# A change to a kernel

A Trainium2 kernel in Tile for eight cores. Each change is traced through the code before it is run; then its result is given, and at the end why.

## The inputs

From the reference program:

~~~python
D_MODEL = 1024
BATCH = 1
SEQ = 512
DEPTH = 1
GRID_W = 64
CTX_LEN = 256
HEAD_DIM = 64
NA_WIDTH = D_MODEL // 2
NA_HEADS = NA_WIDTH // HEAD_DIM
NA_ROWS = 8
NA_COLS = 16
CONV_CH = D_MODEL // 4
CONV_K = 3
FOURIER_WIDTH = D_MODEL - NA_WIDTH - CONV_CH
FOURIER_GROUPS = 4
FOURIER_GROUP_DIM = FOURIER_WIDTH // FOURIER_GROUPS
IN_WIDTH = 3 * NA_WIDTH + 3 * CONV_CH + FOURIER_WIDTH
N_EXPERTS = 16
CAPACITY_FACTOR = 2
EXPERT_HIDDEN = 256 * (-(-8 * D_MODEL // (3 * 256)))
N_MOD = 6
RMS_EPS = 1e-6
NEG_INF = -1e30
kernel_name = 'hybrid_na_conv_fourier_ec_block'
_drawn_inputs = setup_float32
def setup_float32(seed: int = 0) -> dict:
    key = jax.random.key(0)
    ks = jax.random.split(key, 20)
    d = D_MODEL
    nrm = lambda k, shape, s: jax.random.normal(k, shape, jnp.float32) * s
    return {
        'x': nrm(ks[0], (BATCH, SEQ, d), 1.0),
        'c': nrm(ks[1], (BATCH, d), 1.0),
        'ctx': nrm(ks[2], (BATCH, CTX_LEN, d), 1.0),
        'c_ctx': nrm(ks[3], (d,), 1.0),
        'w_mod': nrm(ks[4], (DEPTH, d, N_MOD * d), 0.5 * d ** -0.5),
        'b_mod': nrm(ks[5], (DEPTH, N_MOD * d), 0.02),
        'g_pre_mix': 1.0 + nrm(ks[6], (DEPTH, d), 0.05),
        'g_post_mix': 1.0 + nrm(ks[7], (DEPTH, d), 0.05),
        'g_pre_ffn': 1.0 + nrm(ks[8], (DEPTH, d), 0.05),
        'g_post_ffn': 1.0 + nrm(ks[9], (DEPTH, d), 0.05),
        'w_in': nrm(ks[10], (DEPTH, d, IN_WIDTH), d ** -0.5),
        'rpb': nrm(ks[11], (DEPTH, NA_HEADS, 2 * NA_ROWS - 1, 2 * NA_COLS - 1), 0.1),
        'conv_w': nrm(ks[12], (DEPTH, CONV_K, CONV_CH), CONV_K ** -0.5),
        'g_mix_out': 1.0 + nrm(ks[13], (DEPTH, d), 0.05),
        'w_out': nrm(ks[14], (DEPTH, d, d), d ** -0.5),
        'w_router': nrm(ks[15], (DEPTH, d, N_EXPERTS), d ** -0.5),
        'w_gate': nrm(ks[16], (DEPTH, N_EXPERTS, d, EXPERT_HIDDEN), d ** -0.5),
        'w_up': nrm(ks[17], (DEPTH, N_EXPERTS, d, EXPERT_HIDDEN), d ** -0.5),
        'w_down': nrm(ks[18], (DEPTH, N_EXPERTS, EXPERT_HIDDEN, d), EXPERT_HIDDEN ** -0.5),
    }
def setup_float32(seed=0):
    import zlib
    import numpy as np
    out = dict(_drawn_inputs(seed))
    spreads = {}
    factors = {'g_post_ffn': 3.803, 'rpb': 2.994}
    for name, (base, spread) in spreads.items():
        noise = np.random.default_rng([zlib.crc32(name.encode()), seed]).standard_normal(out[name].shape)
        drawn = base * np.exp(spread * noise) if base else spread * noise
        out[name] = jnp.asarray(drawn.astype(out[name].dtype))
    for name, factor in factors.items():
        out[name] = (out[name] * factor).astype(out[name].dtype)
    return out
def setup_inputs():
    return {k: jnp.asarray(v).astype(jnp.bfloat16) for k, v in setup_float32(0).items()}
~~~

## The kernel

This version passes the check below.

~~~python
import numpy as np
import concourse.bass as bass
from concourse import mybir
BF = mybir.dt.bfloat16
F32 = mybir.dt.float32
ALU = mybir.AluOpType
ACTF = mybir.ActivationFunctionType
AX = mybir.AxisListType
EPS = 1e-6
TINY = 1e-37
def input_shard_spec():
    a = ("core_a", "core_b", "hbm")
    return {
        "w_mod": (None, None, a),
        "w_gate": (None, a, None, None),
        "w_up": (None, a, None, None),
        "w_down": (None, a, None, None),
        "rpb": (None, a, None, None),
        "conv_w": (None, None, a),
    }
def _constants():
    p = np.arange(128)
    t2, ul, ur = np.meshgrid(np.arange(4), np.arange(16), np.arange(8), indexing="ij")
    t = (4 * (ur * 16 + ul) + t2).reshape(-1)
    ang = 2 * np.pi * ((p[:, None] * t[None, :]) % 512) / 512
    cf = np.concatenate([np.cos(ang), -np.sin(ang)], axis=1).astype(np.float32)
    c = np.arange(64)
    a2 = 2 * np.pi * ((c[:, None] * c[None, :]) % 64) / 64
    s = 1.0 / np.sqrt(32768.0)
    dft = np.stack(
        [np.concatenate([np.cos(a2)[:, h * 32:(h + 1) * 32], np.sin(a2)[:, h * 32:(h + 1) * 32]], axis=1) * s for h in range(2)]
    ).astype(np.float32)
    cl = p // 8
    j = np.arange(32)
    ckr = j - 8
    mask = np.zeros((128, 3, 32, 8), np.float32)
    for v, c0 in enumerate((0, 16, 48)):
        cq = c0 + cl
        cs = np.clip(cq - 8, 0, 48)
        ck = c0 + ckr
        ok = (ck[None, :] >= cs[:, None]) & (ck[None, :] < cs[:, None] + 16) & (ck[None, :] >= 0) & (ck[None, :] < 64)
        mask[:, v] = np.where(ok, 0.0, -1e30)[:, :, None]
    r = p % 8
    ohr = np.zeros((15, 8, 128), np.float32)
    for rk in range(8):
        ohr[rk - r + 7, rk, p] = 1.0
    return cf, dft, mask.reshape(128, 768), ohr.reshape(15, 1024)
def kernel(tc, ins, outs):
    import ml_dtypes
    nc = tc.nc
    V, A, T, G, SP = nc.vector, nc.scalar, nc.tensor, nc.gpsimd, nc.sync
    cf, dft, mask, ohr = _constants()
    cf_d = nc.inline_tensor(cf, name="cf_const")
    dft_d = nc.inline_tensor(dft, name="dft_const")
    mask_d = nc.inline_tensor(mask.astype(ml_dtypes.bfloat16), name="mask_const")
    ohr_d = nc.inline_tensor(ohr.astype(ml_dtypes.bfloat16), name="ohr_const")
    pid = nc.partition_id()
    groups = [list(range(8))]
    def bc(ap, shape):
        return ap.to_broadcast(shape)
    from contextlib import ExitStack
    es = ExitStack()
    with es:
        ARENA = 54 * 1024
        NS = 37
        TOP = 15
        RING = es.enter_context(tc.sbuf_pool(name="ring", bufs=1))
        AR = es.enter_context(tc.sbuf_pool(name="arena", bufs=1))
        PS = es.enter_context(tc.psum_pool(name="ps", bufs=1))
        placed = {False: [], True: []}
        def al(name, shape, dt, a, b, top=False):
            size = int(np.prod(shape[1:])) * (4 if dt == F32 else 2)
            size = -(-size // 32) * 32
            off = 0
            for o, s in sorted((o, s) for o, s, pa, pb in placed[top] if not (pb < a or b < pa)):
                if o - off >= size:
                    break
                off = max(off, o + s)
            assert off + size <= (TOP * 4096 if top else ARENA), (name, off + size)
            placed[top].append((off, size, a, b))
            if top:
                return RING.tile(list(shape), dt, name=name, tag=name, offset=NS * 4096 - off - size)
            return AR.tile(list(shape), dt, name=name, tag=name, offset=off)
        def ps(shape=(128, 512), dt=F32, acc=False):
            return PS.tile(list(shape), dt, name="ps", tag="acc" if acc else "ps", bufs=1 if acc else 7)
        END = 99
        bar = tc.no_sync_barrier
        def warm(n, src):
            p_ = ps()
            for _ in range(n):
                T.matmul(p_[:], idb[:], src, start=True, stop=True)
            bar()
        idf = al("idf", [128, 128], F32, 0, END)
        idb = al("idb", [128, 128], BF, 0, END)
        ones = al("ones", [128, 128], F32, 0, END)
        gmat = al("gmat", [128, 128], F32, 0, 6)
        epsc = al("epsc", [128, 1], F32, 0, END)
        dmy = al("dmy", [128, 1], F32, 0, END)
        io64 = al("io64", [64, 64], F32, 0, END)
        vec = al("vec", [128, 104], F32, 0, 6)
        vecc = al("vecc", [128, 16], F32, 0, 6)
        modall = al("modall", [128, 8, 12], F32, 0, 6)
        YR = al("YR", [128, 8, 64], F32, 0, 5.2)
        G1 = al("G1", [128, 8], F32, 0, END)
        A2 = al("A2", [128, 8], F32, 0, END)
        SH2 = al("SH2", [128, 8], F32, 0, END)
        G2 = al("G2", [128, 8], F32, 0, END)
        x1 = al("x1", [128, 8, 64], F32, 0, END)
        GA = al("GA", [128, 8], F32, 0, 6)
        two = al("two", [128, 1], F32, 0, 6)
        wrf = al("wrf", [128, 8, 16], F32, 0, 6)
        vst0 = al("vst0", [16, 128], BF, 0, 0, top=True)
        vstA = al("vstA", [56, 128], BF, 0, 1, top=True)
        vstB = al("vstB", [35, 128], BF, 0, 3)
        wmod = al("wmod", [128, 8, 768], BF, 0, 0, top=True)
        rpbs = al("rpbs", [15, 31], BF, 0, 0, top=True)
        ohrs = al("ohrs", [15, 8, 128], BF, 0, 0, top=True)
        dsel = al("dsel", [128, 16 * 136], BF, 0, 3.4, top=True)
        msk = al("msk", [128, 3, 256], BF, 0, 3.4, top=True)
        xr = al("xr", [128, 6, 1024], BF, 0, 2, top=True)
        w = al("w", [128, 8, 352], BF, 0, 2, top=True)
        cfs = al("cfs", [128, 1024], F32, 0, 4)
        dfts = al("dfts", [64, 64], F32, 0, 4)
        wrb = al("wrb", [128, 8, 16], BF, 0, 4)
        V.memset(vstB[:], 0.0)
        rows = lambda src: src.rearrange("(t p) -> t p", p=128)
        wmv = ins["w_mod"][0].rearrange("(t p) f -> p t f", p=128)
        G.memset(idf[:], 0.0)
        G.affine_select(out=idf[:], in_=idf[:], compare_op=ALU.not_equal, fill=1.0, base=0, pattern=[[-1, 128]], channel_multiplier=1)
        bar()
        first_exchange = ExitStack()
        cc = first_exchange.enter_context(tc.collective(replica_groups=groups, shared_outs=[modall[:], YR[:]], sems=2))
        A.dma_start(out=vst0[0:8, :], in_=rows(ins["c"][0]))
        A.dma_start(out=vst0[8:16, :], in_=rows(ins["c_ctx"]))
        bar()
        A.dma_start(out=wmod[:, 0:4], in_=wmv[:, 0:4])
        A.dma_start(out=wmod[:, 4:8], in_=wmv[:, 4:8])
        bar()
        A.dma_start(out=xr[:, 0:4, :], in_=ins["x"][0].rearrange("(i p) d -> p i d", p=128))
        SP.dma_start(out=rpbs[:], in_=ins["rpb"][0, 0])
        SP.dma_start(out=ohrs[:], in_=ohr_d[:, :].rearrange("d (k p) -> d k p", k=8))
        SP.dma_start(out=vstA[0:48, :], in_=rows(ins["b_mod"][0]))
        SP.dma_start(out=vstA[48:56, :], in_=rows(ins["g_pre_mix"][0]))
        win = ins["w_in"][0].rearrange("(t p) f -> p t f", p=128)
        for g in range(2):
            SP.dma_start(out=w[:, :, 64 * g:64 * g + 64], in_=win[:, :, bass.ds(pid * 64 + 512 * g, 64)])
        for i, nm in enumerate(("g_post_mix", "g_pre_ffn", "g_post_ffn")):
            G.dma_start(out=vstB[8 * i:8 * i + 8, :], in_=rows(ins[nm][0]))
        gm = ins["g_mix_out"][0]
        G.dma_start(out=vstB[24:32, 0:64], in_=gm[0:512].rearrange("(r p) -> r p", p=64))
        G.dma_start(out=vstB[24:32, 64:96], in_=gm[512:768].rearrange("(r p) -> r p", p=32))
        G.dma_start(out=vstB[24:32, 96:128], in_=gm[768:1024].rearrange("(r p) -> r p", p=32))
        G.dma_start(out=vstB[32:35, 0:32], in_=ins["conv_w"][0])
        V.memset(epsc[:], EPS)
        A.activation(dmy[:], epsc[:], ACTF.Exp)
        V.tensor_copy(idb[:], idf[:])
        V.memset(ones[:], 1.0 / 1024)
        V.memset(two[:], 2.0 / 1024)
        V.memset(gmat[:], 0.0)
        V.memset(gmat[0:64, 0:64], 1.0 / 512)
        V.memset(gmat[64:96, 64:96], 1.0 / 256)
        V.memset(gmat[96:128, 96:128], 1.0 / 256)
        V.memset(dsel[:], 0.0)
        G.tensor_copy(dsel[:].rearrange("p (c x) -> p c x", x=136)[:, :, 0:8], idb[:].rearrange("p (c i) -> p c i", i=8))
        G.iota(io64[:], pattern=[[1, 64]], base=0, channel_multiplier=0, allow_small_or_imprecise_dtypes=True)
        natrow = al("natrow", [128, 512], F32, 0, 5.3)
        natc = al("natc", [128, 8], F32, 0, 5.3)
        G.iota(natrow[:].rearrange("p (c r) -> p c r", r=8), pattern=[[1, 64], [64, 8]], base=0, channel_multiplier=0, allow_small_or_imprecise_dtypes=True)
        G.iota(natc[:], pattern=[[8, 8]], base=0, channel_multiplier=0, allow_small_or_imprecise_dtypes=True)
        eT = al("eT", [128, 8, 48], BF, 0, 3.4, top=True)
        V.memset(eT[:], 0.0)
        bar()
        pvt = ps((128, 16), BF)
        T.transpose(pvt[:], vst0[:], idb[0:16, 0:16])
        V.tensor_copy(vecc[:], pvt[:])
        ex = al("ex", [128, 16], F32, 0, 0)
        A.activation(ex[:], vecc[:], ACTF.Exp, scale=-1.0)
        V.tensor_scalar(ex[:], ex[:], 1.0, None, ALU.add)
        V.reciprocal(ex[:], ex[:])
        sil = al("sil", [128, 16], F32, 0, 0)
        V.tensor_tensor(sil[:], vecc[:], ex[:], ALU.mult)
        s4 = al("s4", [128, 8, 4], BF, 0, 0)
        sv = sil[:].rearrange("p (c t) -> p t c", c=2)
        V.tensor_copy(s4[:, :, 0:2], sv)
        V.tensor_tensor(s4[:, :, 2:4], sv, s4[:, :, 0:2], ALU.subtract)
        A.activation(dmy[:], ex[:, 0:1], ACTF.Sqrt, scale=0.0, bias=epsc[:])
        bar()
        pm = ps((128, 6, 4))
        for k in range(8):
            for b in range(6):
                T.matmul(
                    pm[:, b, :], wmod[:, k, b * 128:(b + 1) * 128], s4[:, k, :],
                    start=(k == 0 and b == 0), stop=(k == 7 and b == 5))
        pms = al("pms", [128, 6, 4], F32, 0, 0)
        V.tensor_copy(pms[:], pm[:])
        modl = al("modl", [128, 6, 2], F32, 0, 1)
        V.tensor_tensor(modl[:], pms[:, :, 0:2], pms[:, :, 2:4], ALU.add)
        bar()
        inc = cc.remote_dma_broadcast_einops(
            modall[:], modl[:].rearrange("p b c -> p (b c)"), remote_sem=cc.sems[0], repeat="R p f -> S p R f")
        bar()
        pe_ = ps((128, 8, 31))
        for rk in range(8):
            T.matmul(pe_[:, rk, :], ohrs[:, rk, :], rpbs[:], start=True, stop=True)
        modi = V.tensor_copy(eT[:, :, 8:39], pe_[:])
        bar()
        Y = al("Y", [128, 512], F32, 3, 5)
        first = SP.dma_start(out=w[:, :, 128:192], in_=win[:, :, bass.ds(pid * 64 + 1024, 64)])
        SP.dma_start(out=w[:, :, 192:256], in_=win[:, :, bass.ds((pid // 2) * 64 + 2304, 64)])
        for g in range(3):
            SP.dma_start(out=w[:, :, 256 + 32 * g:288 + 32 * g], in_=win[:, :, bass.ds(pid * 32 + 1536 + 256 * g, 32)])
        tc.add_manual_dep(
            first.ins, modi.ins.name,
            mybir.DependencyInfo(mybir.DependencyClass.Sync, mybir.DependencyReason.DATA),
            reason="the exchange of the modulation goes first",
        )
        SP.dma_start(out=xr[:, 4:6, :], in_=ins["ctx"][0].rearrange("(i p) d -> p i d", p=128))
        SP.dma_start(out=msk[:], in_=mask_d[:, :].rearrange("p (v f) -> p v f", v=3))
        SP.dma_start(out=dfts[:], in_=dft_d[bass.ds(pid % 2, 1), :, :].rearrange("a p f -> (a p) f"))
        SP.dma_start(out=wrb[:], in_=ins["w_router"][0].rearrange("(t p) e -> p t e", p=128))
        cfd = SP.dma_start(out=cfs[:], in_=cf_d[:, :])
        stream = [cfd]
        def wdma(out, in_):
            d = SP.dma_start(out=out, in_=in_)
            if len(stream) >= 3:
                tc.add_manual_dep(
                    d.ins, stream[-3].ins.name,
                    mybir.DependencyInfo(mybir.DependencyClass.Sync, mybir.DependencyReason.DATA),
                    reason="bounded depth of the weight stream",
                )
            stream.append(d)
        nslot = [0]
        def slot(shape, n=1):
            i = nslot[0]
            nslot[0] += n
            return RING.tile(shape, BF, name=f"wt{i}", tag=f"wt{i}", offset=(i % NS) * 4096)
        wov = ins["w_out"][0]
        wo = slot([128, 8, 1024], 4)
        SP.dma_start(out=wo[0:64], in_=wov[0:512].rearrange("(r p) d -> p r d", p=64))
        wdma(wo[64:96], wov[512:768].rearrange("(r p) d -> p r d", p=32))
        wdma(wo[96:128], wov[768:1024].rearrange("(r p) d -> p r d", p=32))
        NC = 11
        gt, ut, dt_, db = {}, {}, {}, {}
        jobs = []
        def load(store, key, shape, part, view):
            def job():
                t = slot(shape)
                wdma(t[:] if part is None else t[:, :part, :], view)
                store[key] = t
            jobs.append(job)
        def pump(upto):
            while jobs and nslot[0] < upto:
                jobs.pop(0)()
        def stream_expert(e):
            gv = ins["w_gate"][0, e].rearrange("(t p) f -> p t f", p=128)
            uv = ins["w_up"][0, e].rearrange("(t p) f -> p t f", p=128)
            dv = ins["w_down"][0, e].rearrange("(t p) d -> p t d", p=128)
            for ci in range(NC):
                j = 256 * ci
                for store, view in ((gt, gv), (ut, uv)):
                    load(store, (e, ci), [128, 8, 256], None, view[:, :, j:j + 256])
                if e == 0:
                    load(dt_, ci, [128, 2, 1024], None, dv[:, 2 * ci:2 * ci + 2, :])
            if e == 1:
                for cb in range(4):
                    for f0 in range(0, 22, 8):
                        f1 = min(22, f0 + 8)
                        load(db, (cb, f0 // 8), [128, 8, 256], f1 - f0, dv[:, f0:f1, cb * 256:cb * 256 + 256])
        stream_expert(0)
        stream_expert(1)
        pump(NS - TOP)
        with first_exchange:
            cc.wait_inc(cc.sems[0], inc, acquire=[modall[:]])
            pbb = ps((128, 32, 8), acc=True)
            def shift(cl):
                s = 15 - cl
                T.matmul(
                    pbb[:], dsel[:, cl * 128:cl * 128 + 128], eT[:, :, s:s + 32].rearrange("p r j -> p j r"),
                    start=(cl == 0), stop=(cl == 15))
            for cl in range(9):
                shift(cl)
            bar()
            BB = al("BB", [128, 3, 256], BF, 0, 4)
            xT = al("xT", [128, 8, 512], BF, 1, 3.4, top=True)
            cT = al("cT", [128, 8, 256], BF, 1, 3.1, top=True)
            junk = al("junk", [128, 1024], BF, 1, 2, top=True)
            for k in range(8):
                pt = ps((128, 512), BF)
                for i in range(4):
                    T.transpose(pt[:, i * 128:(i + 1) * 128], xr[:, i, k * 128:(k + 1) * 128], idb[:])
                (A.copy if k % 2 else V.tensor_copy)(xT[:, k, :].rearrange("p (c r) -> p r c", r=8), pt[:].rearrange("p (r c) -> p r c", r=8))
            bar()
            pvt = ps((128, 56), BF)
            T.transpose(pvt[:], vstA[:], idb[0:56, 0:56])
            V.tensor_copy(vec[:, 0:56], pvt[:])
            bmod, gpre = vec[:, 0:48], vec[:, 48:56]
            bar()
            mod = al("mod", [128, 48, 2], F32, 1, 4)
            V.tensor_tensor(
                mod[:], modall[:].rearrange("p r (b c) -> p (r b) c", c=2),
                bc(bmod.unsqueeze(2), [128, 48, 2]), ALU.add)
            a1 = al("a1", [128, 2, 8], F32, 1, 2, top=True)
            for c in range(2):
                V.scalar_tensor_tensor(a1[:, c, :], mod[:, 8:16, c], 1.0, gpre, ALU.add, ALU.mult)
            bar()
            wh = al("wh", [128, 8, 352], BF, 1, 3.4, top=True)
            wl = al("wl", [128, 8, 352], BF, 1, 3.4, top=True)
            wch = al("wch", [128, 8, 128], BF, 1, 3.1, top=True)
            wcl = al("wcl", [128, 8, 128], BF, 1, 3.1, top=True)
            for c0, c1 in ((0, 192), (192, 352)):
                for k in range(8):
                    A.activation(wh[:, k, c0:c1], w[:, k, c0:c1], ACTF.Copy, scale=a1[:, 0, k:k + 1])
                    V.scalar_tensor_tensor(
                        wl[:, k, c0:c1], w[:, k, c0:c1], a1[:, 0, k:k + 1], wh[:, k, c0:c1], ALU.mult, ALU.subtract)
                    if c0 == 0:
                        G.tensor_scalar(wch[:, k, :], w[:, k, 64:192], a1[:, 1, k:k + 1], None, ALU.mult)
                bar()
            for k in range(0, 8, 2):
                pt = ps((128, 2, 256), BF)
                for kk in range(2):
                    for i in range(2):
                        T.transpose(pt[:, kk, i * 128:(i + 1) * 128], xr[:, 4 + i, (k + kk) * 128:(k + kk + 1) * 128], idb[:])
                V.tensor_copy(cT[:, k:k + 2, :], pt[:])
            bar()
            ss = al("ss", [128, 6], F32, 1, 2, top=True)
            rs = al("rs", [128, 6], F32, 1, 2, top=True)
            R = al("R", [128, 768], F32, 1, 3.4, top=True)
            junk2 = al("junk2", [128, 1024], BF, 1, 2, top=True)
            for i in range(5):
                A.activation(junk[:], xr[:, i, :], ACTF.Square, accum_out=ss[:, i:i + 1])
            for k in range(8):
                V.scalar_tensor_tensor(wcl[:, k, :], w[:, k, 64:192], a1[:, 1, k:k + 1], wch[:, k, :], ALU.mult, ALU.subtract)
            for i in range(5, 6):
                V.scalar_tensor_tensor(junk2[:], xr[:, i, :], 1.0, xr[:, i, :], ALU.mult, ALU.mult, accum_out=ss[:, i:i + 1])
            bar()
            shl = al("shl", [128, 8, 2, 2], BF, 1, 2, top=True)
            V.tensor_copy(shl[:, :, :, 0], mod[:, 0:8, :])
            V.tensor_tensor(shl[:, :, :, 1], mod[:, 0:8, :], shl[:, :, :, 0], ALU.subtract)
            A.activation(rs[:], ss[:], ACTF.Sqrt, bias=epsc[:], scale=1.0 / 1024)
            bar()
            A.activation(dmy[:], ss[:, 0:1], ACTF.Exp, scale=0.0)
            bar()
            cols = ((0, 128, 0), (128, 256, 0), (256, 352, 0), (64, 192, 1))
            pg = {}
            def project(gi):
                c0, c1, which = cols[gi]
                n = c1 - c0
                pp = ps((128, 256 if which else 512))
                hi, lo, src = (wch, wcl, cT) if which else (wh, wl, xT)
                o0 = 0 if which else c0
                for k in range(8):
                    T.matmul(pp[0:n, :], hi[:, k, o0:o0 + n], src[:, k, :], start=(k == 0), stop=False)
                    T.matmul(pp[0:n, :], lo[:, k, o0:o0 + n], src[:, k, :], start=False, stop=(k == 7))
                pg[gi] = pp
                bar()
            tA = al("tA", [128, 512], F32, 3, 3.1, top=True)
            tD = al("tD", [128, 256], F32, 3.1, 3.2, top=True)
            tB = al("tB", [128, 512], F32, 3.2, 3.3, top=True)
            tC = al("tC", [96, 512], F32, 3.4, 4, top=True)
            qT = al("qT", [64, 512], F32, 3, 4, top=True)
            kT = al("kT", [64, 640], F32, 3, 4, top=True)
            kcT = al("kcT", [64, 256], F32, 3, 4)
            vT = al("vT", [64, 640], F32, 3, 4, top=True)
            vcT = al("vcT", [64, 256], F32, 3, 4)
            fT = al("fT", [64, 512], F32, 3, 4, top=True)
            project(0)
            project(1)
            project(3)
            for t in (kT, vT):
                G.memset(t[:, 0:64], 0.0)
                G.memset(t[:, 576:640], 0.0)
            for cl in range(9, 16):
                shift(cl)
            bar()
            rsi = al("rsi", [128, 6], F32, 1, 3, top=True)
            V.reciprocal(rsi[:], rs[:])
            pr = ps()
            for i in range(4):
                T.matmul(pr[:, i * 128:(i + 1) * 128], bc(rsi[:, i:i + 1], [128, 128]), idf[:], start=True, stop=True)
            A.copy(R[:, 0:512].rearrange("p (c r) -> p r c", r=8), pr[:].rearrange("p (r c) -> p r c", r=8))
            pr2 = ps((128, 256))
            for i in range(2):
                T.matmul(pr2[:, i * 128:(i + 1) * 128], bc(rsi[:, 4 + i:5 + i], [128, 128]), idf[:], start=True, stop=True)
            A.copy(R[:, 512:768], pr2[:])
            bar()
            pb = ps((128, 4, 2))
            bias = al("bias", [128, 4], F32, 2, 4)
            for gi, (c0, c1, which) in enumerate(cols):
                for k in range(8):
                    T.matmul(pb[0:c1 - c0, gi, :], w[:, k, c0:c1], shl[:, k, which, :], start=(k == 0), stop=(k == 7))
            for gi, (c0, c1, which) in enumerate(cols):
                n = c1 - c0
                V.tensor_reduce(bias[0:n, gi:gi + 1], pb[0:n, gi, :], AX.X, ALU.add)
            bar()
            project(2)
            V.tensor_tensor(tA[:], pg[0][:], R[:, 0:512], ALU.mult)
            A.activation(kT[:, 64:576], tA[64:128, :], ACTF.Identity, bias=bias[64:128, 0:1])
            V.tensor_scalar(qT[:], tA[0:64, :], bias[0:64, 0:1], 0.125, ALU.add, ALU.mult)
            V.tensor_tensor(tD[:], pg[3][:], R[:, 512:768], ALU.mult)
            V.tensor_scalar(kcT[:], tD[0:64, :], bias[0:64, 3:4], None, ALU.add)
            A.activation(vcT[:], tD[64:128, :], ACTF.Identity, bias=bias[64:128, 3:4])
            V.tensor_tensor(tB[:], pg[1][:], R[:, 0:512], ALU.mult)
            V.tensor_scalar(vT[:, 64:576], tB[0:64, :], bias[0:64, 1:2], None, ALU.add)
            A.activation(
                fT[:].rearrange("p (r c) -> p c r", r=8), tB[64:128, :].rearrange("p (c r) -> p c r", r=8),
                ACTF.Identity, bias=bias[64:128, 1:2])
            bar()
            V.tensor_tensor(
                BB[:], bc(pbb[:].rearrange("p j r -> p (j r)").unsqueeze(1), [128, 3, 256]), msk[:], ALU.add)
            V.tensor_tensor(tC[:], pg[2][0:96, :], R[0:96, 0:512], ALU.mult)
            xm = al("xm", [128, 8, 64], BF, 3, END)
            G.tensor_copy(xm[:], xT[:, :, bass.ds(pid * 64, 64)])
            G.tensor_copy(wrf[:], wrb[:])
            pvt = ps((128, 35), BF)
            T.transpose(pvt[:], vstB[:], idb[0:35, 0:35])
            V.tensor_copy(vec[:, 56:91], pvt[:])
            gpost, gpf, gpo = (vec[:, 56 + 8 * i:64 + 8 * i] for i in range(3))
            gmx = vec[:, 80:88]
            cw = vec[0:32, 88:91]
            bar()
            pS = []
            def score(b):
                p_ = ps()
                T.matmul(p_[:, 0:256], qT[:, b * 128:(b + 1) * 128], kT[:, b * 128:b * 128 + 256], start=True, stop=False)
                T.matmul(p_[:, 0:256], idb[:], BB[:, (0, 1, 1, 2)[b], :], start=False, stop=True)
                T.matmul(p_[:, 256:512], qT[:, b * 128:(b + 1) * 128], kcT[:], start=True, stop=True)
                pS.append(p_)
                bar()
            score(0)
            score(1)
            pv = ps((128, 7, 64))
            for jx in range(5):
                T.transpose(pv[:, jx, :], vT[:, jx * 128:(jx + 1) * 128], idf[0:64, 0:64])
            for jx in range(2):
                T.transpose(pv[:, 5 + jx, :], vcT[:, jx * 128:(jx + 1) * 128], idf[0:64, 0:64])
            bar()
            score(2)
            score(3)
            pd = ps((128, 4, 64))
            for a in range(4):
                T.matmul(pd[:, a, :], fT[:, a * 128:(a + 1) * 128], dfts[:], start=True, stop=True)
            bar()
            bgS = al("bgS", [32, 512], F32, 3.6, 4, top=True)
            cgS = al("cgS", [32, 512], F32, 3.6, 4, top=True)
            uS = al("uS", [32, 512], F32, 3.6, 4, top=True)
            zp = al("zp", [32, 514], F32, 3.6, 4, top=True)
            A.activation(cgS[:], tC[32:64, :], ACTF.Identity, bias=bias[32:64, 2:3])
            A.activation(uS[:], tC[64:96, :], ACTF.Identity, bias=bias[64:96, 2:3])
            G.memset(zp[:, 0:1], 0.0)
            G.memset(zp[:, 513:514], 0.0)
            G.tensor_tensor(
                zp[:, 1:513].rearrange("p (r c) -> p c r", r=8), cgS[:].rearrange("p (c r) -> p c r", r=8),
                uS[:].rearrange("p (c r) -> p c r", r=8), ALU.mult)
            G.tensor_scalar(bgS[:], tC[0:32, :], bias[0:32, 2:3], None, ALU.add)
            vk = al("vk", [128, 7, 64], F32, 3.4, 4)
            sS, mx, sm = [], [], []
            for b in range(4):
                mx.append(al(f"mx{b}", [128, 1], F32, 3, 4))
                sm.append(al(f"sm{b}", [128, 1], F32, 3, 4))
                sS.append(al(f"sS{b}", [128, 512], F32, 3.3, 4, top=True))
            def top(b):
                V.tensor_reduce(mx[b][:], pS[b][:], AX.X, ALU.max, negate=True)
                A.activation(sS[b][:], pS[b][:], ACTF.Exp, bias=mx[b][:], accum_out=sm[b][:])
                bar()
            def norm(b):
                V.reciprocal(sm[b][:], sm[b][:])
                V.tensor_scalar(sS[b][:], sS[b][:], sm[b][:], None, ALU.mult)
                bar()
            pna = ps((64, 512), acc=True)
            sTs = [al(f"sT{b}", [128, 512], F32, 4, 4, top=True) for b in range(4)]
            pTs = {}
            def attend(b):
                pT = pTs[b] = ps()
                for c in range(4):
                    T.transpose(pT[:, c * 128:(c + 1) * 128], sS[b][:, c * 128:(c + 1) * 128], idf[:])
                bar()
            def evac(b):
                (V.tensor_copy if b == 0 else A.copy)(sTs[b][:], pTs[b][:])
                bar()
            def values(b):
                for c, vi in enumerate((b, b + 1, 5, 6)):
                    T.matmul(pna[:, b * 128:(b + 1) * 128], vk[:, vi, :], sTs[b][:, c * 128:(c + 1) * 128], start=(c == 0), stop=(c == 3))
                bar()
            top(0)
            top(1)
            norm(0)
            V.tensor_copy(vk[:], pv[:])
            attend(0)
            top(2)
            norm(1)
            evac(0)
            attend(1)
            top(3)
            norm(2)
            evac(1)
            values(0)
            attend(2)
            norm(3)
            evac(2)
            values(1)
            attend(3)
            evac(3)
            values(2)
            ds_ = al("ds", [128, 4, 64], F32, 4, 4, top=True)
            V.tensor_copy(ds_[:], pd[:])
            ef = al("ef", [128, 2, 64], F32, 4, 4, top=True)
            gh = al("gh", [128, 2, 64], F32, 4, 4, top=True)
            V.tensor_tensor(ef[:], ds_[:, 0:2, :], ds_[:, 2:4, :], ALU.add)
            V.tensor_tensor(gh[:], ds_[:, 0:2, :], ds_[:, 2:4, :], ALU.subtract)
            ab = al("ab", [128, 4, 64], F32, 4, 4, top=True)
            V.tensor_tensor(ab[:, 0, :], ef[:, 0, :], ef[:, 1, :], ALU.add)
            V.tensor_tensor(ab[:, 2, :], ef[:, 0, :], ef[:, 1, :], ALU.subtract)
            V.tensor_tensor(ab[:, 1, 0:32], gh[:, 0, 0:32], gh[:, 1, 32:64], ALU.subtract)
            V.tensor_tensor(ab[:, 1, 32:64], gh[:, 0, 32:64], gh[:, 1, 0:32], ALU.add)
            V.tensor_tensor(ab[:, 3, 0:32], gh[:, 0, 0:32], gh[:, 1, 32:64], ALU.add)
            V.tensor_tensor(ab[:, 3, 32:64], gh[:, 0, 32:64], gh[:, 1, 0:32], ALU.subtract)
            pf = ps((32, 4, 128))
            for t2 in range(4):
                T.matmul(pf[:, t2, :], ab[:, t2, 0:32], cfs[:, t2 * 128:(t2 + 1) * 128], start=True, stop=False)
                T.matmul(pf[:, t2, :], ab[:, t2, 32:64], cfs[:, 512 + t2 * 128:512 + (t2 + 1) * 128], start=False, stop=True)
            bar()
            zc = al("zc", [32, 512], F32, 3.6, 4, top=True)
            V.tensor_scalar(zc[:], zp[:, 0:512], cw[:, 0:1], None, ALU.mult)
            V.scalar_tensor_tensor(zc[:], zp[:, 1:513], cw[:, 1:2], zc[:], ALU.mult, ALU.add)
            V.scalar_tensor_tensor(zc[:], zp[:, 2:514], cw[:, 2:3], zc[:], ALU.mult, ALU.add)
            V.tensor_tensor(
                Y[64:96, :].rearrange("p (c r) -> p c r", r=8), bgS[:].rearrange("p (c r) -> p c r", r=8),
                zc[:].rearrange("p (r c) -> p c r", r=8), ALU.mult)
            A.copy(
                Y[96:128, :].rearrange("p (l t r) -> p t l r", t=4, r=8),
                pf[:].rearrange("p t (l r) -> p t l r", r=8))
            values(3)
            V.tensor_copy(Y[0:64, :], pna[:])
            A.activation(dmy[:], sTs[3][:, 0:1], ACTF.Sqrt, scale=0.0, bias=epsc[:])
            bar()
            pump(NS)
            inc = cc.remote_dma_broadcast_einops(YR[:], Y[:], remote_sem=cc.sems[1], rearrange="R p (S t) -> S p R t")
            cc.wait_inc(cc.sems[1], inc, acquire=[YR[:]])
        HG = al("HG", [64, 8, 1024], BF, 5, 6)
        AF = al("AF", [64, 8, 2], F32, 5, 7)
        with tc.collective(replica_groups=groups, shared_outs=[AF[:], HG[:]], sems=2) as cc:
            def ot(v):
                return bc(v.unsqueeze(1), [128, 8, 64])
            def od(v):
                return bc(v.unsqueeze(2), [128, 8, 64])
            V.tensor_tensor(G1[:], mod[:, 16:24, 0], gpost, ALU.mult)
            V.scalar_tensor_tensor(A2[:], mod[:, 32:40, 0], 1.0, gpf, ALU.add, ALU.mult)
            V.tensor_tensor(GA[:], G1[:], A2[:], ALU.mult)
            V.tensor_copy(SH2[:], mod[:, 24:32, 0])
            V.tensor_tensor(G2[:], mod[:, 40:48, 0], gpo, ALU.mult)
            xA = al("xA", [128, 8, 64], F32, 5, 5.3)
            xsq = al("xsq", [128, 8, 64], F32, 5, 5.1)
            V.tensor_tensor(xA[:], xm[:], od(A2[:]), ALU.mult)
            A.activation(xsq[:], xm[:], ACTF.Square)
            pc = ps((64, 16))
            for d in range(8):
                T.matmul(pc[:], bc(SH2[:, d:d + 1], [128, 64]), wrf[:, d, :], start=(d == 0), stop=(d == 7))
            shr = al("shr", [64, 16], F32, 5, 6)
            A.copy(shr[:], pc[:])
            px_ = ps((64, 16))
            for d in range(8):
                T.matmul(px_[:], xA[:, d, :], wrf[:, d, :], start=(d == 0), stop=(d == 7))
            xr_ = al("xAwr", [64, 16], F32, 5, 6)
            A.copy(xr_[:], px_[:])
            def colsum(src, col):
                p_ = ps((64, 1))
                for d in range(8):
                    T.matmul(p_[:], src[:, d, :], col, start=(d == 0), stop=(d == 7))
                return p_
            p_ = colsum(xsq, ones[:, 0:1])
            sxx = al("sxx", [64, 1], F32, 5, 6)
            A.copy(sxx[:], p_[:])
            xAT = al("xAT", [64, 1024], F32, 5, 6)
            natd = al("natd", [128, 1], F32, 4, 5)
            pt64 = ps((64, 1))
            T.matmul(pt64[:], natrow[0:1, 0:64], ones[0:1, 0:1], start=True, stop=True)
            for hh in range(2):
                A.activation(natd[hh * 64:hh * 64 + 64, 0:1], pt64[:], ACTF.Copy, scale=1024.0)
            V.tensor_scalar(natc[:], natc[:], natd[:, 0:1], None, ALU.add)
            bar()
            warm(4, wo[:, 0, 0:512])
            sq = al("sq", [128, 8, 64], F32, 5.15, 5.45)
            sr = al("sr", [128, 64], F32, 5.15, 5.2)
            rgr = al("rgr", [128, 64], F32, 5.15, 5.3)
            yn = al("yn", [128, 8, 64], F32, 5.15, 5.3)
            yhl = al("yhl", [128, 2, 8, 64], BF, 5.15, 5.3)
            A.activation(sq[:], YR[:], ACTF.Square)
            V.tensor_tensor(yn[:], YR[:], od(gmx), ALU.mult)
            V.tensor_reduce(sr[:], sq[:].rearrange("p r t -> p t r"), AX.X, ALU.add)
            pq = ps((128, 64))
            T.matmul(pq[:], gmat[:], sr[:], start=True, stop=True)
            A.activation(rgr[:], pq[:], ACTF.Sqrt, bias=epsc[:])
            V.reciprocal(rgr[:], rgr[:])
            bar()
            pxt = []
            for q in range(2):
                p_ = ps((64, 512))
                for dd in range(4):
                    T.transpose(p_[:, dd * 128:(dd + 1) * 128], xA[:, 4 * q + dd, :], idf[:])
                pxt.append(p_)
            warm(3, wo[:, 0, 0:512])
            V.tensor_tensor(yn[:], yn[:], ot(rgr[:]), ALU.mult)
            A.copy(yhl[:, 0], yn[:])
            V.tensor_tensor(yhl[:, 1], yn[:], yhl[:, 0], ALU.subtract)
            bar()
            mt = al("mt", [128, 8, 512], BF, 5.2, 6)
            for r in range(8):
                V.tensor_scalar(mt[:, r, :], natrow[:], natc[:, r:r + 1], -TINY, ALU.is_lt, ALU.mult)
            for q in range(2):
                A.copy(xAT[:, q * 512:q * 512 + 512], pxt[q][:])
            po = ps((128, 8, 64), acc=True)
            for h in range(2):
                for d in range(8):
                    for r in range(8):
                        T.matmul(
                            po[:, d, :], wo[:, r, d * 128:(d + 1) * 128], yhl[:, h, r, :],
                            start=(r == 0 and h == 0 and d == 0), stop=(r == 7 and h == 1 and d == 7))
            bar()
            pump(NS + 4)
            uA = al("uA", [128, 8, 64], F32, 5.4, 5.5)
            ux = al("ux", [128, 8, 64], F32, 5.4, 5.5)
            usq = al("usq", [128, 8, 64], F32, 5.4, 5.5)
            A.activation(sq[:], po[:], ACTF.Square)
            V.tensor_tensor(x1[:], po[:], od(G1[:]), ALU.mult)
            V.tensor_tensor(uA[:], x1[:], od(A2[:]), ALU.mult)
            A.activation(usq[:], x1[:], ACTF.Square)
            bar()
            spo = colsum(sq, ones[:, 0:1])
            rg = al("rg", [64, 1], F32, 5.4, END)
            A.activation(rg[:], spo[:], ACTF.Sqrt, bias=epsc[0:64])
            pl = ps((64, 16))
            for d in range(8):
                T.matmul(pl[:], uA[:, d, :], wrf[:, d, :], start=(d == 0), stop=(d == 7))
            bar()
            sru = al("sru", [128, 64], F32, 5.4, 5.5)
            srx = al("srx", [128, 64], F32, 5.4, 5.5)
            V.tensor_tensor(ux[:], x1[:], xm[:], ALU.mult)
            V.tensor_reduce(sru[:], usq[:].rearrange("p r t -> p t r"), AX.X, ALU.add)
            V.reciprocal(rg[:], rg[:])
            V.tensor_reduce(srx[:], ux[:].rearrange("p r t -> p t r"), AX.X, ALU.add)
            suu = ps((64, 1))
            T.matmul(suu[:], sru[:], ones[:, 0:1], start=True, stop=True)
            sux = ps((64, 1))
            T.matmul(sux[:], srx[:], two[:, 0:1], start=True, stop=True)
            bar()
            pUT = []
            for q in range(2):
                p_ = ps((64, 512))
                for dd in range(4):
                    T.transpose(p_[:, dd * 128:(dd + 1) * 128], uA[:, 4 * q + dd, :], idf[:])
                pUT.append(p_)
            bar()
            warm(14, mt[:, 0, :])
            ms = al("ms", [64, 1], F32, 5.6, 6)
            rc1 = al("rc1", [64, 1], F32, 5.6, 6)
            lg = al("lg", [64, 16], F32, 5.6, 6)
            lm = al("lm", [64, 1], F32, 5.6, 6)
            aff = al("aff", [64, 16], F32, 5, 6)
            ls = al("ls", [64, 1], F32, 5.6, 6)
            V.tensor_copy(lm[:], sux[:])
            V.scalar_tensor_tensor(ms[:], suu[:], rg[:], lm[:], ALU.mult, ALU.add)
            V.scalar_tensor_tensor(ms[:], ms[:], rg[:], sxx[:], ALU.mult, ALU.add)
            A.activation(rc1[:], ms[:], ACTF.Sqrt, bias=epsc[0:64])
            A.activation(dmy[0:64], rc1[:], ACTF.Exp, scale=0.0)
            V.scalar_tensor_tensor(lg[:], pl[:], rg[:], xr_[:], ALU.mult, ALU.add)
            V.reciprocal(rc1[:], rc1[:])
            V.scalar_tensor_tensor(lg[:], lg[:], rc1[:], shr[:], ALU.mult, ALU.add)
            V.tensor_reduce(lm[:], lg[:], AX.X, ALU.max, negate=True)
            bar()
            A.activation(aff[:], lg[:], ACTF.Exp, bias=lm[:], accum_out=ls[:])
            y2 = al("y2", [64, 1024], F32, 5.6, 6)
            hm = al("hm", [64, 1024], BF, 5.6, 6)
            V.scalar_tensor_tensor(y2[:, 0:512], pUT[0][:], rg[:], xAT[:, 0:512], ALU.mult, ALU.add)
            V.reciprocal(ls[:], ls[:])
            V.tensor_scalar(aff[:], aff[:], ls[:], None, ALU.mult)
            bar()
            inc = cc.remote_dma_broadcast_einops(AF[:], aff[:], remote_sem=cc.sems[0], rearrange="R p (S e) -> S p R e")
            cc.wait_inc(cc.sems[0], inc, acquire=[AF[:]])
            A.activation(hm[:, 0:512], y2[:, 0:512], ACTF.Copy, scale=rc1[:])
            V.scalar_tensor_tensor(y2[:, 512:1024], pUT[1][:], rg[:], xAT[:, 512:1024], ALU.mult, ALU.add)
            A.activation(hm[:, 512:1024], y2[:, 512:1024], ACTF.Copy, scale=rc1[:])
            A.activation(dmy[0:64], y2[:, 1023:1024], ACTF.Silu, scale=0.0)
            inc = cc.remote_dma_broadcast_einops(HG[:], hm[:], remote_sem=cc.sems[1], repeat="R p f -> S p R f")
            cc.wait_inc(cc.sems[1], inc, acquire=[HG[:]])
            bar()
            acol = al("acol", [128, 8], F32, 6, 6)
            for e in range(2):
                V.tensor_copy(acol[e * 64:(e + 1) * 64, :], AF[:, :, e])
            pa = ps()
            for r in range(8):
                for e in range(2):
                    T.matmul(
                        pa[e * 64:(e + 1) * 64, r * 64:(r + 1) * 64], bc(AF[:, r, e:e + 1], [64, 64]), idf[0:64, 0:64],
                        start=True, stop=True)
            bar()
            warm(16, mt[:, 0, :])
            rank = al("rank", [128, 8], F32, 6, 6)
            jk = [al(f"jk{i}", [128, 512], BF, 6, 6) for i in range(2)]
            for r in range(8):
                V.scalar_tensor_tensor(
                    jk[r % 2][:], pa[:], acol[:, r:r + 1], mt[:, r, :], ALU.subtract, ALU.is_gt, accum_out=rank[:, r:r + 1])
            rk2 = al("rk2", [64, 2, 8], F32, 6, 6)
            S = al("S", [64, 2, 8, 64], BF, 6, 7)
            xsT = al("xsT", [128, 2, 8, 64], BF, 6, END)
            Sg = al("Sg", [64, 8, 2, 64], BF, 6, 7)
            def select(e):
                V.tensor_tensor(
                    S[:, e], bc(io64[:].unsqueeze(1), [64, 8, 64]), bc(rk2[:, e, :].unsqueeze(2), [64, 8, 64]), ALU.is_equal)
            def gather(e):
                px = ps((128, 8, 64))
                for d in range(8):
                    for r in range(8):
                        T.matmul(px[:, d, :], HG[:, r, d * 128:(d + 1) * 128], S[:, e, r, :], start=(r == 0), stop=(r == 7))
                V.tensor_tensor(xsT[:, e], px[:], od(SH2[:]), ALU.add)
            V.tensor_copy(rk2[:, 0, :], rank[0:64, :])
            select(0)
            A.copy(rk2[:, 1, :], rank[64:128, :])
            select(1)
            bar()
            gather(0)
            bar()
            for e in range(2):
                G.tensor_tensor(Sg[:, :, e, :], S[:, e], bc(AF[:, :, e].unsqueeze(2), [64, 8, 64]), ALU.mult)
        pump(10 ** 6)
        OG = [al(f"OG{cb}", [128, 8, 256], BF, 7, END) for cb in range(4)]
        SGm = al("SGm", [128, 8, 64], BF, 7, END)
        hid1 = al("hid1", [128, 22, 64], BF, 7, END)
        slr = [al(f"sl{i}", [128, 2, 64], F32, 7, END) for i in range(2)]
        hidr = [al(f"hq{i}", [128, 2, 64], BF, 7, END) for i in range(2)]
        oT = al("oT", [128, 8, 64], BF, 7, END)
        oS = al("oS", [128, 1024], BF, 7, END)
        sgT = al("sgT", [128, 512], BF, 7, END)
        x1t = al("x1t", [64, 1024], F32, 7, END)
        g2t = al("g2t", [64, 1024], F32, 7, END)
        def gate_up(e, ci):
            pgu = ps((128, 2, 2, 64))
            for wi, store in enumerate((gt, ut)):
                t = store[e, ci]
                for f in range(2):
                    for k in range(8):
                        T.matmul(pgu[:, wi, f, :], t[:, k, f * 128:(f + 1) * 128], xsT[:, e, k, :], start=(k == 0), stop=(k == 7))
            sl = slr[ci % 2]
            A.activation(sl[:], pgu[:, 0], ACTF.Silu)
            hid = hidr[ci % 2][:] if e == 0 else hid1[:, 2 * ci:2 * ci + 2, :]
            V.tensor_tensor(hid, sl[:], pgu[:, 1], ALU.mult)
            return hid
        def token_rows(q):
            sl_ = slice(q * 512, q * 512 + 512)
            p0 = ps((64, 512), BF)
            p1 = ps((64, 512))
            p2 = ps((64, 512))
            for dd in range(4):
                d = 4 * q + dd
                c_ = slice(dd * 128, dd * 128 + 128)
                T.transpose(p0[:, c_], xm[:, d, :], idb[:])
                T.transpose(p1[:, c_], x1[:, d, :], idf[:])
                T.matmul(p2[:, c_], bc(G2[:, d:d + 1], [128, 64]), idf[:], start=True, stop=True)
            A.copy(x1t[:, sl_], p0[:])
            V.scalar_tensor_tensor(x1t[:, sl_], p1[:], rg[:], x1t[:, sl_], ALU.mult, ALU.add)
            A.copy(g2t[:, sl_], p2[:])
        with tc.collective(replica_groups=groups, shared_outs=[t[:] for t in OG] + [SGm[:]], sems=9) as cc:
            pD0 = ps((128, 8, 64), acc=True)
            def down0(ci, hid):
                t = dt_[ci]
                for f in range(2):
                    for d in range(8):
                        T.matmul(pD0[:, d, :], t[:, f, d * 128:(d + 1) * 128], hid[:, f, :], start=(ci == 0 and f == 0 and d == 0), stop=(ci == NC - 1 and f == 1 and d == 7))
            hid = gate_up(0, 0)
            for ci in range(NC):
                nxt = gate_up(0, ci + 1) if ci + 1 < NC else None
                down0(ci, hid)
                hid = nxt
                if ci == 1:
                    gather(1)
                if ci == 2:
                    pst = ps((128, 8, 64), BF)
                    for r in range(8):
                        T.transpose(pst[:, r, :], Sg[:, r, :, :].rearrange("p e s -> p (e s)"), idb[0:64, 0:64])
                    V.tensor_copy(sgT[:], pst[:].rearrange("p r t -> p (r t)"))
                    inc = cc.remote_dma_broadcast_einops(SGm[:], sgT[:], remote_sem=cc.sems[0], rearrange="R p (S t) -> S p R t")
                    cc.wait_inc(cc.sems[0], inc, acquire=[SGm[:]])
            V.tensor_copy(oT[:], pD0[:])
            hid = gate_up(1, 0)
            pot = ps((64, 1024), BF)
            for d in range(8):
                T.transpose(pot[:, d * 128:(d + 1) * 128], oT[:, d, :], idb[:])
            V.tensor_copy(oS[0:64, :], pot[:])
            for cb in range(4):
                inc = cc.remote_dma_broadcast_einops(
                    OG[cb][0:64], oS[0:64, cb * 256:cb * 256 + 256], remote_sem=cc.sems[1 + cb], repeat="R p f -> S p R f")
                cc.wait_inc(cc.sems[1 + cb], inc, acquire=[OG[cb][0:64]])
            for ci in range(1, NC):
                gate_up(1, ci)
                if ci in (2, 4):
                    token_rows(ci // 2 - 1)
            A.activation(dmy[:], hid1[:, 21, 0:1], ACTF.Sqrt, scale=0.0, bias=epsc[:])
            fs = al("fs", [64, 4], F32, 7, END)
            jf = al("jf", [64, 256], F32, 7, END)
            for cb in range(4):
                pD = ps((128, 256))
                for f in range(22):
                    t, fi = db[cb, f // 8], f % 8
                    T.matmul(pD[64:128, :], hid1[:, f, :], t[:, fi, :], start=(f == 0), stop=(f == 21))
                V.tensor_copy(oS[64:128, cb * 256:cb * 256 + 256], pD[64:128, :])
                inc = cc.remote_dma_broadcast_einops(
                    OG[cb][64:128], oS[64:128, cb * 256:cb * 256 + 256], remote_sem=cc.sems[5 + cb], repeat="R p f -> S p R f")
                cc.wait_inc(cc.sems[5 + cb], inc, acquire=[OG[cb][64:128]])
            fr = al("fr", [64, 1], F32, 7, END)
            ob = al("ob", [64, 1024], BF, 7, END)
            for cb in range(4):
                pF = ps((64, 256))
                for r in range(8):
                    T.matmul(pF[:], SGm[:, r, :], OG[cb][:, r, :], start=(r == 0), stop=(r == 7))
                A.activation(jf[:], pF[:], ACTF.Square, accum_out=fs[:, cb:cb + 1])
                V.tensor_tensor(g2t[:, cb * 256:cb * 256 + 256], pF[:], g2t[:, cb * 256:cb * 256 + 256], ALU.mult)
        O = slot([64, 8, 1024], 4)
        with tc.collective(replica_groups=groups, shared_outs=[O[:]], sems=1) as cc:
            V.tensor_reduce(fr[:], fs[:], AX.X, ALU.add)
            A.activation(fr[:], fr[:], ACTF.Sqrt, bias=epsc[0:64], scale=1.0 / 1024)
            V.reciprocal(fr[:], fr[:])
            for q in range(2):
                sl_ = slice(q * 512, q * 512 + 512)
                V.scalar_tensor_tensor(ob[:, sl_], g2t[:, sl_], fr[:], x1t[:, sl_], ALU.mult, ALU.add)
            inc = cc.remote_dma_broadcast_einops(O[:], ob[:], remote_sem=cc.sems[0], repeat="R p f -> S p R f")
            cc.wait_inc(cc.sems[0], inc, acquire=[O[:]])
        ov = outs[0][0].rearrange("(r R l) d -> l r R d", r=8, R=8)
        for l in range(8):
            (SP, A)[l % 2].dma_start(out=ov[l], in_=O[l * 8:(l + 1) * 8, :, :])
~~~

## The check

Each version is built for the chip and then run in the instruction-level simulator with its race detector on. The run must end, and the outputs must be finite and agree with the reference within bounds. A version can fail by a data race, a semaphore race, a deadlock, NaN or inf, wrong values, a read of memory that it has not written, or a refusal by the build. The simulator fills memory that was never written with NaN and refuses most reads of bytes that still belong to an earlier tile. Tile gives a tile its slot at its first write; tiles of one tag take their slots in the order in which the code first writes them, while other ready work may be reordered; a deadlock over slots is found when the kernel is built.

## Change 1, to the kernel above

~~~diff
--- before.py
+++ after.py
@@ -796,6 +796,19 @@
             A.activation(dmy[:], hid1[:, 21, 0:1], ACTF.Sqrt, scale=0.0, bias=epsc[:])
             fs = al("fs", [64, 4], F32, 7, END)
             jf = al("jf", [64, 256], F32, 7, END)
+            fr = al("fr", [64, 1], F32, 7, END)
+            fb = al("fb", [64, 1], F32, 7, END)
+            ob = al("ob", [64, 1024], BF, 7, END)
+            def combine(cb):
+                pF = ps((64, 256))
+                for r in range(8):
+                    T.matmul(pF[:], SGm[:, r, :], OG[cb][:, r, :], start=(r == 0), stop=(r == 7))
+                A.activation(jf[:], pF[:], ACTF.Square, accum_out=fs[:, cb:cb + 1])
+                V.tensor_tensor(g2t[:, cb * 256:cb * 256 + 256], pF[:], g2t[:, cb * 256:cb * 256 + 256], ALU.mult)
+                if cb == 2:
+                    V.tensor_reduce(fb[:], fs[:, 0:3], AX.X, ALU.add)
+                    V.tensor_scalar(fb[:], fb[:], 1.0 / 1024, EPS, ALU.mult, ALU.add)
+                bar()
             for cb in range(4):
                 pD = ps((128, 256))
                 for f in range(22):
@@ -805,24 +818,22 @@
                 inc = cc.remote_dma_broadcast_einops(
                     OG[cb][64:128], oS[64:128, cb * 256:cb * 256 + 256], remote_sem=cc.sems[5 + cb], repeat="R p f -> S p R f")
                 cc.wait_inc(cc.sems[5 + cb], inc, acquire=[OG[cb][64:128]])
-            fr = al("fr", [64, 1], F32, 7, END)
-            ob = al("ob", [64, 1024], BF, 7, END)
-            for cb in range(4):
-                pF = ps((64, 256))
-                for r in range(8):
-                    T.matmul(pF[:], SGm[:, r, :], OG[cb][:, r, :], start=(r == 0), stop=(r == 7))
-                A.activation(jf[:], pF[:], ACTF.Square, accum_out=fs[:, cb:cb + 1])
-                V.tensor_tensor(g2t[:, cb * 256:cb * 256 + 256], pF[:], g2t[:, cb * 256:cb * 256 + 256], ALU.mult)
+                bar()
+                if cb:
+                    combine(cb - 1)
+            combine(3)
         O = slot([64, 8, 1024], 4)
-        with tc.collective(replica_groups=groups, shared_outs=[O[:]], sems=1) as cc:
-            V.tensor_reduce(fr[:], fs[:], AX.X, ALU.add)
-            A.activation(fr[:], fr[:], ACTF.Sqrt, bias=epsc[0:64], scale=1.0 / 1024)
+        with tc.collective(replica_groups=groups, shared_outs=[O[:]], sems=2) as cc:
+            A.activation(fr[:], fs[:, 3:4], ACTF.Sqrt, bias=fb[:], scale=1.0 / 1024)
             V.reciprocal(fr[:], fr[:])
+            ov = outs[0][0].rearrange("(r R l) d -> l r R d", r=8, R=8)
+            incs = []
             for q in range(2):
                 sl_ = slice(q * 512, q * 512 + 512)
                 V.scalar_tensor_tensor(ob[:, sl_], g2t[:, sl_], fr[:], x1t[:, sl_], ALU.mult, ALU.add)
-            inc = cc.remote_dma_broadcast_einops(O[:], ob[:], remote_sem=cc.sems[0], repeat="R p f -> S p R f")
-            cc.wait_inc(cc.sems[0], inc, acquire=[O[:]])
-        ov = outs[0][0].rearrange("(r R l) d -> l r R d", r=8, R=8)
-        for l in range(8):
-            (SP, A)[l % 2].dma_start(out=ov[l], in_=O[l * 8:(l + 1) * 8, :, :])
+                incs.append(cc.remote_dma_broadcast_einops(O[:, :, sl_], ob[:, sl_], remote_sem=cc.sems[q], repeat="R p f -> S p R f"))
+            for q in range(2):
+                sl_ = slice(q * 512, q * 512 + 512)
+                cc.wait_inc(cc.sems[q], incs[q], acquire=[O[:, :, sl_]])
+                for h, eng in enumerate((SP, A)):
+                    eng.dma_start(out=ov[4 * h:4 * h + 4, :, :, sl_], in_=O[32 * h:32 * h + 32, :, sl_].rearrange("(l r) R d -> l r R d", r=8))
~~~

### Trace

**1. The diff, hunk by hunk.**
- Hunk 1: `fr` and `ob` are allocated earlier, and `fb` [64,1] F32 is new. `combine(cb)` holds the old body (PSUM tag "ps", `jf`, `fs`, `g2t`), plus a partial sum into `fb` at cb 2.
- Hunk 2, loop: `bar()` follows each `wait_inc`, then `combine(cb - 1)`; `combine(3)` comes last.
- Hunk 2, tail: `sems=2`. `fr` comes from `fs[:, 3:4]` with bias `fb`. `O` is broadcast in two column halves on sems 0 and 1. The stores move inside the collective and become four DMAs in place of eight, with a new split of `O`'s partitions.

**2. Interleaving of `combine`.**
Trips:
- cb=0: pD0, send on sem 5, wait, bar.
- cb=1: pD1, send on sem 6, wait, bar, combine(0).
- cb=3: send on sem 8, wait, bar, combine(2), then combine(3).

Does `combine(cb-1)` read `OG[cb-1]` before it has arrived? Its lower half was acquired by `acquire=[OG[cb][0:64]]` and its upper half by `acquire=[OG[cb][64:128]]` one trip earlier. `SGm` was acquired at ci 2. Both precede the reads in the code. Closed.

**3. Can the earlier waits deadlock across cores?**
Each core issues the send for cb before its own wait for cb. A send needs only `oS[64:128, ...]`, copied from that trip's `pD`. `combine(0)` stands between the sends of cb 1 and cb 2, and needs only cb 0 data, which every core sends without needing a later trip. There is no cycle: the send of cb depends on receipts up to cb-1 at most. The semaphores 5 to 8 still carry one broadcast each.

**4. PSUM.**
`pF` [64,256] F32 takes one of the 7 "ps" slots, as does `pD`. First-write order is pD0, pD1, pF0, pD2, pF1, pD3, pF2, pF3: eight tiles in all. By the time the slots wrap, their readers (`V.tensor_copy`, the Square, the multiply) come earlier in the code, so a release does not wait on a later tile. The Square on ScalarE and the multiply on VectorE both read `pF`; same-bank accesses by two engines within a tile are serialized. Each matmul group of `pF` uses `start=(r == 0)` in its own bank. Nothing fails here.

**5. Arithmetic of `fb` and `fr`.**
At cb 2, `fs` columns 0, 1 and 2 have been written by the three `accum_out=fs[:, cb:cb + 1]`. `fb` = (fs0+fs1+fs2)/1024 + EPS. Then `fr` = Sqrt(fs3/1024 + fb), which equals the old Sqrt(sum/1024 + EPS). Bias `fb[:]` is [64,1] on partitions 0 to 63, the same range as the input. `tensor_scalar` takes two immediates with mult and add, which is legal on VectorE. `fs[:, 3:4]` is written by `combine(3)` before the read. `jf` is overwritten by successive ScalarE writes with no other reader.

Sqrt is the table warmed by `dmy` before the loop, and only Square runs between. `fb` takes 32 bytes of the arena.

**6. The removed wait.**
The single `cc.wait_inc(cc.sems[0], inc, acquire=[O[:]])` is replaced by two waits, q=0 on `sems[0]` and q=1 on `sems[1]`. Each semaphore has one increment source, so no wait can be met by the other half. The stores for q read only `O[..., sl_]`, the half just acquired. Both sends are issued before either wait, so no core holds back its second send. `O[:, :, sl_]` is [64,8,512] and `ob[:, sl_]` is [64,512], which fits "R p f -> S p R f". Closed by the matching `cc.sems[q]` and `sl_`.

**7. Where `O` lies.**
The slots used before it are 4 + 33 + 22 + 12 = 71. Then 71 % 37 = 34, and four slots reach index 37, one beyond NS - 1. The printed limit checks are only in `al`, and the ring pool's extent is set by its tiles; the unchanged line `O = slot([64, 8, 1024], 4)` has the same place as before. No new overlap arises.

**8. Index map of the stores.**
`ov` has dims l, r, R, d with DRAM strides 1024, 65536, 8192 and 1. Before, `ov[l]` was paired with partitions 8l to 8l+7, so p = 8l + r. Now h=0 covers l 0 to 3 with partitions 0 to 31, and h=1 covers l 4 to 7 with 32 to 63. `"(l r) R d -> l r R d", r=8` gives p = 8l + r again. As flat indexing the shapes [4,8,8,512] agree and every output element is named once. Logically the values are right.

**9. Is that operand legal as a DMA source?**
The SBUF side is l stepping 8 partitions (count 4), r stepping 1 partition (count 8), R stepping 1024 elements (count 8), d stepping 1 (count 512). The second dim steps whole partitions.

The Trainium skill's DMA Bandwidth & Descriptors page says an SBUF-side pattern whose non-leading dim steps whole partitions is mis-addressed, because the partition comes from dim 0 only and later steps run inside that partition's row. It warns that such a pattern can build and run.

Could the pattern collapse before it is lowered? On the SBUF side l and r together cover 32 partitions. On the DRAM side l has stride 1024 and r 65536, so l and r do not merge there; only r and R do (65536 = 8 × 8192). The two sides' groupings conflict, so a joint walk needs four dims: 4, 8, 8, 512. The R and d dims cannot merge in SBUF either, since the half-width slice leaves stride 1024 against a run of 512.

The old store had dims r (8 partitions), R and d: three at most, with the partition only in dim 0. The other plain DMAs printed, such as `"(t p) f -> p t f"`, also walk at most three dims and keep the SBUF partition leading. This four-dim walk is therefore new, and the illegal form survives simplification.

**10. How it would show.**
If the operand is refused, that is met at build, before any instruction runs. If it were lowered as written, r would step along the row past `O`'s 16 KiB, giving foreign bytes or wrong values. If the partition split were read flat, the outputs would be right. The printed lines do not show which treatment applies.

**11. Weighing.**
Steps 2 to 7 leave no race, semaphore or deadlock fault. The one remaining fault is `O[32 * h:32 * h + 32, :, sl_].rearrange(...)`, a four-dim DMA source with two partition dims that cannot be folded against the DRAM side. It is present on every schedule. The forecast is a refusal at build, with wrong values as the next likeliest result and a pass possible if the pattern is handled flat.

Verdict before the run: the build refuses it (chance of passing: 33 in 100).

### Result

The version read memory that it had not written, or went out of bounds.

~~~text
concourse.bass_interp.WorkerFailure: Worker process crashed during simulation: 1 (exit code 1), 2 (exit code 1), 3 (exit code 1), 4 (exit code 1), 5 (exit code 1), 6 (exit code 1), 7 (exit code 1), 8 (exit code 1)
Worker 1 raised ValueError: wt71_2652: access pattern [[65536, 4], [1024, 64], [1, 512]] at element offset 0, with 2-byte elements, spans bytes [0, 130048) of each partition, counted from the tensor's first byte there, but the tensor's bytes there are [0, 16384). On trn2 a run past the end does not wrap into the next partition: it lands on whatever is allocated after the tensor in the same one. Keep the access inside the tensor, or allocate one tensor that covers the whole range
(The other workers' errors are in this exception's `raised`, and on stderr.)
~~~

## Trying a fix

Step 9 of the trace found this. The refused source of `wt71`, which is `O`, has l as [65536, 4] and folds r and R into [1024, 64], so r runs along the row: 63 × 1024 + 512 elements end at byte 130048, against 16384.

~~~diff
--- before.py
+++ after.py
@@ -836,4 +836,4 @@
                 sl_ = slice(q * 512, q * 512 + 512)
                 cc.wait_inc(cc.sems[q], incs[q], acquire=[O[:, :, sl_]])
-                for h, eng in enumerate((SP, A)):
-                    eng.dma_start(out=ov[4 * h:4 * h + 4, :, :, sl_], in_=O[32 * h:32 * h + 32, :, sl_].rearrange("(l r) R d -> l r R d", r=8))
+                for l in range(8):
+                    (SP, A)[l % 2].dma_start(out=ov[l, :, :, sl_], in_=O[l * 8:(l + 1) * 8, :, sl_])
~~~

Each store now reads eight partitions through dim 0, then R with step 1024 and 512 contiguous elements, all inside the 16384-byte row; `ov[l, :, :, sl_]` has the same order r, R, d. The halves, their waits and the early `combine` stay. The stores grow from four to sixteen. The crash may have hidden a race between the interleaved column halves of `O`, or wrong values, but their bytes are disjoint and each has its own semaphore, so a pass is likely. Chance of passing: 83 in 100.

The patched version passed the check.

The run confirms that eight partitions in dim 0 per store keep the source inside `O`'s row; the patched version was not run on a chip. The patch cures the fault. The column halves, their two waits and the early `combine` stay. It gives up only the grouping of four `l` values into one DMA: there are sixteen stores where the change had four. No race hidden by the crash appeared.

## Why change 1 failed

The rule that decides the case is that the partitions of a DMA's SBUF source come from dim 0 alone; it is stated on the Trainium skill's DMA page. Every later dim is a step within one partition's row.

The kernel before the change kept to it with `O[l * 8:(l + 1) * 8, :, :]`, whose r lies in dim 0.

The fault would hold on a chip: that page says that such a pattern builds and runs and takes bytes past the tensor in the same partition.

The trace in hindsight. Steps 9 and 10 found the operand, then drew the wrong result from it. Step 9 says a "joint walk needs four dims: 4, 8, 8, 512" because the groupings conflict. It missed that r and R merge on the SBUF side too (8192 = 8 × 1024), as they do in DRAM. Three dims suffice, so nothing about dim count forced a refusal, and the "four-dim DMA source" of step 11 is wrong for the same reason.

Step 9 had itself cited the rule that the pattern "can build and run". Step 10 placed any refusal at build, but this one came from the simulator during the run. It also allowed a flat reading, although the rule cited in step 9 excludes one. Step 11 still ranked a build refusal first, which nothing printed supported. Step 10 already had r stepping "past `O`'s 16 KiB", which is the access out of bounds that the run reported.

Steps 3 and 6 treat `wait_inc` as if it could hold back sends; here it only declares a count, and accesses to the acquired buffers wait. Their conclusions stand. In step 3 the send of cb follows only combines up to cb-2, so its bound is loose.

To carry over. When the SBUF side of a load or store is regrouped by `rearrange`, check that only dim 0 steps partitions (a destination walked through a DGE shape register is exempt), fold the later dims, and compare their span in bytes with the tensor's row.
